# A change to a kernel

A Trainium2 kernel in Tile. Each change is traced through the code before it is run; then its result is given, and at the end why.

## The inputs

From the reference program:

~~~python
D_MODEL = 1024
BATCH = 1
SEQ = 1024
DEPTH = 1
CONV_DIM = D_MODEL
CONV_KERNEL = 31
SSM_EXPAND = 2
SSM_DIM = SSM_EXPAND * D_MODEL
SSM_HEAD_DIM = 64
SSM_HEADS = SSM_DIM // SSM_HEAD_DIM
SSM_GROUPS = 4
SSM_STATE = 128
SSM_CONV = 4
SSM_CHUNK = 128
SSM_BC = 2 * SSM_GROUPS * SSM_STATE
FFN_DIM = 2816
FFN_CONV = 3
DN_ALPHA = (2 * DEPTH) ** 0.25
DN_BETA = (8 * DEPTH) ** -0.25
LN_EPS = 1e-5
RMS_EPS = 1e-5
IN_SIZES = (2 * CONV_DIM, SSM_DIM, SSM_DIM + SSM_BC, SSM_HEADS, D_MODEL, D_MODEL)
IN_DIM = sum(IN_SIZES)
kernel_name = "hybrid_conformer_ssd_deepnorm"
_drawn_inputs = setup_inputs
def setup_inputs(seed: int = 0) -> dict:
    key = jax.random.key(seed)
    ks = jax.random.split(key, 32)
    f32 = jnp.float32
    nrm = lambda k, shape, s: (jax.random.normal(k, shape, f32) * s).astype(f32)
    gain = lambda k, shape: 1.0 + 0.05 * jax.random.normal(k, shape, f32)
    small = lambda k, shape: 0.02 * jax.random.normal(k, shape, f32)
    dt0 = jnp.exp(jax.random.uniform(ks[12], (DEPTH, SSM_HEADS), f32)
                  * (math.log(0.1) - math.log(0.001)) + math.log(0.001))
    return {
        "x": jax.random.normal(ks[0], (BATCH, SEQ, D_MODEL), f32),
        "ln_in_g": gain(ks[1], (D_MODEL,)),
        "ln_in_b": small(ks[2], (D_MODEL,)),
        "w_in": nrm(ks[3], (DEPTH, D_MODEL, IN_DIM), D_MODEL ** -0.5),
        "conv_dw_w": nrm(ks[4], (DEPTH, CONV_KERNEL, CONV_DIM), CONV_KERNEL ** -0.5),
        "conv_dw_b": small(ks[5], (DEPTH, CONV_DIM)),
        "conv_ln_g": gain(ks[6], (DEPTH, CONV_DIM)),
        "conv_ln_b": small(ks[7], (DEPTH, CONV_DIM)),
        "w_conv_out": nrm(ks[8], (DEPTH, CONV_DIM, D_MODEL), DN_BETA * CONV_DIM ** -0.5),
        "ssm_conv_w": nrm(ks[9], (DEPTH, SSM_CONV, SSM_DIM + SSM_BC), SSM_CONV ** -0.5),
        "ssm_conv_b": small(ks[10], (DEPTH, SSM_DIM + SSM_BC)),
        "ssm_dt_bias": dt0 + jnp.log(-jnp.expm1(-dt0)),
        "ssm_a_log": jnp.log(jax.random.uniform(ks[13], (DEPTH, SSM_HEADS), f32, 1.0, 16.0)),
        "ssm_d": gain(ks[14], (DEPTH, SSM_HEADS)),
        "ssm_norm_w": gain(ks[15], (DEPTH, SSM_DIM)),
        "w_ssm_out": nrm(ks[16], (DEPTH, SSM_DIM, D_MODEL), DN_BETA * SSM_DIM ** -0.5),
        "w_o": nrm(ks[17], (DEPTH, D_MODEL, D_MODEL), DN_BETA * D_MODEL ** -0.5),
        "ln1_g": gain(ks[18], (DEPTH, D_MODEL)),
        "ln1_b": small(ks[19], (DEPTH, D_MODEL)),
        "w_ffn_up": nrm(ks[20], (DEPTH, D_MODEL, 2 * FFN_DIM), DN_BETA * D_MODEL ** -0.5),
        "ffn_dw_w": nrm(ks[21], (DEPTH, FFN_CONV, 2 * FFN_DIM), FFN_CONV ** -0.5),
        "ffn_dw_b": small(ks[22], (DEPTH, 2 * FFN_DIM)),
        "w_ffn_down": nrm(ks[23], (DEPTH, FFN_DIM, D_MODEL), DN_BETA * FFN_DIM ** -0.5),
        "ln2_g": gain(ks[24], (DEPTH, D_MODEL)),
        "ln2_b": small(ks[25], (DEPTH, D_MODEL)),
    }
def setup_inputs(seed=0):
    import zlib
    import numpy as np
    out = dict(_drawn_inputs(seed))
    spreads = {}
    factors = {'ln_in_b': 2.68,
     'conv_dw_b': 8.0,
     'conv_ln_g': 8.0,
     'conv_ln_b': 43.425,
     'ssm_conv_b': 8.0,
     'ssm_d': 8.0,
     'ssm_norm_w': 6.706,
     'ln1_b': 2.833,
     'ffn_dw_b': 8.0,
     'ln2_b': 2.812}
    for name, (base, spread) in spreads.items():
        noise = np.random.default_rng([zlib.crc32(name.encode()), seed]).standard_normal(out[name].shape)
        drawn = base * np.exp(spread * noise) if base else spread * noise
        out[name] = __import__('jax').numpy.asarray(drawn.astype(out[name].dtype))
    for name, factor in factors.items():
        out[name] = (out[name] * factor).astype(out[name].dtype)
    return out
~~~

## The kernel

This version passes the check below. Parts that the changes do not touch are left out, as marked.

~~~python
from contextlib import ExitStack
import concourse.bass as bass
import concourse.tile as tile
from concourse import mybir
from concourse.masks import make_identity, make_lower_triangular, make_upper_triangular
from concourse._compat import with_exitstack
F32 = mybir.dt.float32
F32R = mybir.dt.float32r
AF = mybir.ActivationFunctionType
ALU = mybir.AluOpType
AX = mybir.AxisListType
PSUM = bass.MemoryType.PSUM
DRAM = bass.MemoryType.DRAM
P = 128
D = 1024
T = 1024
HALF = 512
KD = D // P
FF = 2816
NF = FF // P
KC = 31
HEADS = 32
GROUPS = 4
HP = 64
ALPHA = 2.0 ** 0.25
EPS = 1e-5
PC_DTB = 0
PC_CW = 1
PC_CB = PC_CW + 8 * KC
PC_LG = PC_CB + 8
PC_LB = PC_LG + 8
PC_SW = PC_LB + 8
PC_SB = PC_SW + 24 * 4
PC_FW = PC_SB + 24
PC_FB = PC_FW + 44 * 3
PC_SD = PC_FB + 44
PC_NW = PC_SD + 16
PC_N = PC_NW + 16
RW_ING, RW_INB, RW_1G, RW_1B, RW_2G, RW_2B = (i * D for i in range(6))
RW_AL = 6 * D
RW_N = RW_AL + HEADS
CT_A, CT_G, CT_X, CT_B, CT_C, CT_GA, CT_GB, CT_Z = 0, 8, 16, 32, 36, 40, 48, 56
CT_N = 72
class Parts(tuple):
    def __getitem__(self, at):
        return tuple.__getitem__(self, at[1])[(at[0], *at[2:])]
@with_exitstack
def kernel_body(
    ctx: ExitStack,
    tc: tile.TileContext,
    x: bass.AP,
    wcol: bass.AP,
    wdt: bass.AP,
    wconv: bass.AP,
    wssm: bass.AP,
    wo: bass.AP,
    wup: bass.AP,
    wdown: bass.AP,
    pcol: bass.AP,
    prow: bass.AP,
    gin: bass.AP,
    gcol: bass.AP,
    out: bass.AP,
):
    nc = tc.nc
    V, A, G, TE, SY = nc.vector, nc.scalar, nc.gpsimd, nc.tensor, nc.sync
    def pool(name, bufs=1, **kw):
        return tc.tile_pool(name=name, bufs=bufs, reuse_waits="tile", **kw)
    const = ctx.enter_context(tc.tile_pool(name="const", bufs=1))
    big = ctx.enter_context(tc.tile_pool(name="big", bufs=4))
    wst = ctx.enter_context(tc.tile_pool(name="wst", bufs=3))
    wsp = ctx.enter_context(tc.tile_pool(name="wsp", bufs=3))
    dram = ctx.enter_context(tc.tile_pool(name="scr", bufs=1, space=DRAM))
    pacc = ctx.enter_context(tc.tile_pool(name="pacc", bufs=4, space=PSUM))
    psm = ctx.enter_context(tc.tile_pool(name="psm", bufs=4, space=PSUM))
    n_ps = [0]
    def bank(which):
        n_ps[0] += 1
        pl, tag = (pacc, "acc") if which else (psm, "sm")
        return pl.tile([P, 512], F32, tag=tag, name=f"{tag}{n_ps[0]}")
    ident = const.tile([P, P], F32, name="ident")
    make_identity(nc, ident)
    state_stack = ExitStack()
    statep = state_stack.enter_context(pool("states", side="right"))
    upper = statep.tile([P, P], F32, name="upper")
    make_upper_triangular(nc, upper, 1.0, diag=True)
    later = statep.tile([P, P], F32, name="later")
    make_lower_triangular(nc, later, 1.0, diag=False)
    ones = statep.tile([P, P], F32, name="ones")
    V.memset(ones, 1.0)
    mean_w = const.tile([P, P], F32, name="mean_w")
    V.memset(mean_w, 1.0 / D)
    eps = const.tile([P, 1], F32, name="eps")
    V.memset(eps, EPS)
    quads = const.tile([P, HEADS], F32, name="quads")
    V.tensor_reduce(
        out=quads, in_=ident.rearrange("p (j h) -> p h j", j=4), axis=AX.X, op=ALU.add
    )
    pc = const.tile([P, PC_N + 80], F32, name="pc")
    a_log = statep.tile([P, HEADS], F32, name="a_log")
    u_halo = statep.tile([P, 24, 3], F32, name="u_halo")
    G.memset(u_halo, 0.0)
    v_halo = statep.tile([P, 8, KC - 1], F32, name="v_halo")
    G.memset(v_halo, 0.0)
    states = [statep.tile([P, HALF], F32, name=f"state{g}") for g in range(GROUPS)]
    dts = [statep.tile([P, 4, HEADS], F32, name=n) for n in ("dtv", "wds")]
    edc = statep.tile([P, 2, 4, HEADS], F32, name="edc")
    acs = statep.tile([P, 4, HEADS], F32, name="acs")
    h_scr = dram.tile([HALF, D], F32, name="h_scr")
    h1_scr = dram.tile([T, D], F32, name="h1_scr")
    first_scr = [dram.tile([2, P, HALF], F32, name=f"first_scr{j}") for j in range(NF)]
    NK = NF // 2
    b11_scr = [dram.tile([P, HALF], F32, name=f"b11_scr{k}") for k in range(NK)]
    t1_scr = [dram.tile([P, HALF], F32, name=f"t1_scr{k}") for k in range(NK)]
    b2_scr, t32_scr = (
        [dram.tile([P, T], F32, name=f"{n}_scr{k}") for k in range(NK)] for n in ("b2", "t32")
    )
    acs_scr = [dram.tile([P, P], F32, name=f"acs_scr{i}") for i in range(2)]
    nrm_scr = [dram.tile([4, P], F32, name=f"nrm_scr{i}") for i in range(2 * GROUPS)]
    c_scr = [dram.tile([8, P, HALF], F32, name=f"c_scr{i}") for i in range(2)]
    g_scr = [dram.tile([8, P, HALF], F32, name=f"g_scr{i}") for i in range(2)]
    low_scr = {
        ct: dram.tile([P, D], F32, name=f"low_scr{ct}")
# ... lines 124 to 126 left out
    y_scr = [dram.tile([8, P, HALF], F32, name=f"y_scr{i}") for i in range(2)]
    casts, los, exps = [], [], []
    def weights(src, name, keep=None, kept=None, sub=V):
        with tc.high_priority(offset=4000):
            st = wst.tile([P, D], F32, tag="st", name=f"st_{name}")
            SY.dma_start(st, src)
            w = wsp.tile([P, 2, D], F32R, tag="w", name=f"w_{name}")
            casts.append(A.copy(w[:, 0, :], st))
            if kept is not None:
                SY.dma_start(w[:, 1, :].bitcast(F32), kept)
            else:
                los.append(
                    sub.tensor_tensor(
                        out=w[:, 1, :], in0=st, in1=w[:, 0, :].bitcast(F32), op=ALU.subtract
                    )
                )
            if keep is not None:
                SY.dma_start(keep, w[:, 1, :].bitcast(F32))
        return w
    def col_weights(hh, ct, sub=V):
        scr = low_scr.get(ct)
        return weights(
            wcol[ct], f"c{hh}_{ct}", None if hh else scr, scr if hh else None, sub
        )
    def issue_after(later, earlier):
        tc.add_manual_dep(
            later.ins,
            earlier.ins.name,
            mybir.DependencyInfo(mybir.DependencyClass.NoSync, mybir.DependencyReason.DATA),
            reason="issue order",
        )
    def big_tile(name):
        return Parts(big.tile([P, KD, HALF], F32R, tag="big", name=f"{name}_{i}") for i in "hl")
    def mm3(ps, wa, xa, start, stop, more=False):
        TE.matmul(ps, wa(0), xa(0), start=start, stop=False, skip_group_check=more)
        TE.matmul(ps, wa(0), xa(1), start=False, stop=False, skip_group_check=more)
        TE.matmul(ps, wa(1), xa(0), start=False, stop=stop, skip_group_check=more)
    def project(ps, w, xs):
        for k in range(KD):
            mm3(
                ps,
                lambda i: w[:, i, k * P : (k + 1) * P],
                lambda i: xs[:, i, k, :],
                k == 0,
                k == KD - 1,
            )
    def split_to(dst, j, src):
        A.copy(dst[:, 0, j, :], src)
        V.tensor_tensor(
            out=dst[:, 1, j, :], in0=src, in1=dst[:, 0, j, :].bitcast(F32), op=ALU.subtract
        )
    def transpose_to(dst, src, t, k0, n):
        for q in range(0, n, 4):
            pt = bank(0)
            for i in range(4):
                TE.transpose(
                    pt[:, i * P : (i + 1) * P], src[:, (q + i) * P : (q + i + 1) * P], ident
                )
            pv = pt.rearrange("p (k t) -> p k t", k=4)
            hi = dst[:, 0, k0 + q : k0 + q + 4, t * P : (t + 1) * P]
            lo = dst[:, 1, k0 + q : k0 + q + 4, t * P : (t + 1) * P]
            A.copy(hi, pv)
            V.tensor_tensor(out=lo, in0=pv, in1=hi.bitcast(F32), op=ALU.subtract)
    def row(pl, start, n, name, tag=None, eng=SY):
        r = pl.tile([P, n], F32, tag=tag or name, name=name)
        eng.dma_start(r, prow[start : start + n].partition_broadcast(P))
        return r
    def ln_part(pl, t, st, q):
        return V.bn_stats(out=st[:, q, :], in_=t[:, q * 512 : (q + 1) * 512])
    def ln_stats(pl, tiles, name, sts=None, keep=None):
        n = len(tiles)
        if keep is None:
            mv = pl.tile([P, n, 2], F32, tag="ln_mv", bufs=2, name=f"mv_{name}")
            rs = pl.tile([P, n], F32, tag="ln_rs", bufs=2, name=f"rs_{name}")
        else:
            mv, rs = keep
        for i, t in enumerate(tiles):
            if sts:
                st = sts[i]
            else:
                st = pl.tile([P, 2, 6], F32, tag="ln_st", bufs=2, name=f"st_{name}{i}")
                for q in range(2):
                    part = ln_part(pl, t, st, q)
                    if keep is not None:
                        parts_of.append(part)
            aggr = V.bn_aggr(out=mv[:, i, :], in_=st)
            if keep is not None:
                aggrs.append(aggr)
        root = A.activation(out=rs, in_=mv[:, :, 1], func=AF.Sqrt, bias=eps)
        if keep is not None:
            in_order.append(root)
        V.reciprocal(out=rs, in_=rs)
        return mv, rs
    def ln_apply(t, mv, rs, i, g, b):
        one = V.scalar_tensor_tensor(
            out=t, in0=t, scalar=mv[:, i, 0:1], in1=g, op0=ALU.subtract, op1=ALU.mult
        )
        two = V.scalar_tensor_tensor(
            out=t, in0=t, scalar=rs[:, i : i + 1], in1=b, op0=ALU.mult, op1=ALU.add
        )
        return one, two
    def warm(n):
        with tc.high_priority(offset=6000):
            pt = bank(0)
            for i in range(n):
                q = i % 4 * P
                TE.transpose(pt[:, q : q + P], ident, ident)
    in_order, parts_of, offs, aggrs, lows = [], [], [], [], []
    in_norm = statep.tile([P, 16], F32, name="in_norm")
# ... lines 236 to 242 left out
    def ln_in_first():
        hT = big_tile("hT0")
        with pool("lnin0", side="right") as pl:
            xts = []
            gb = pl.tile([P, 2 * KD], F32, name="gb_col")
            with tc.high_priority(offset=6000):
                A.dma_start(gb, gcol)
            for t in range(4):
                with tc.high_priority(offset=6000 if t < 2 else 3500):
                    xt = pl.tile([P, D], F32, tag="x", bufs=4, name=f"x0_{t}")
                    SY.dma_start(xt, x[t * P : (t + 1) * P, :])
                    xts.append(xt)
            SY.dma_start(pc[:, :PC_N], pcol)
            SY.dma_start(a_log, prow[RW_AL : RW_AL + HEADS].partition_broadcast(P))
            for pair in range(2):
                with tc.high_priority(offset=3500 if pair else 6000):
                    pts = [bank(0).rearrange("p (k t) -> p k t", k=2) for _ in range(4)]
                    for i in range(2):
                        t = 2 * pair + i
                        mv, rs = ln_stats(pl, xts[t : t + 1], f"in0_{t}", keep=in_norms[t])
                        xh = pl.tile([P, D], F32, tag="xh", bufs=2, name=f"xh{t}")
# ... lines 264 to 272 left out
                        else:
                            off = pl.tile([P, 1], F32, name=f"off{t}")
                            offs.append(
                                V.scalar_tensor_tensor(
                                    out=off,
# ... lines 278 to 292 left out
                    f = pl.tile([P, KD, 2 * P], F32, tag="f", bufs=2, name=f"f{pair}")
                    for low in range(2):
                        for k in range(KD):
                            src = pts[k // 2][:, k % 2, :]
                            dst = f[:, k, :] if low else hT[:, 0, k, ts]
                            g, b = (gb[:, n + k : n + k + 1] for n in (0, KD))
                            if k % 2 or low > pair:
# ... lines 300 to 302 left out
                                if low:
                                    issue_after(by_act, last_hi)
                                    lows.append(by_act)
                            else:
                                by_dve = V.tensor_scalar(
                                    out=dst, in0=src, scalar1=g, scalar2=b, op0=ALU.mult, op1=ALU.add
                                )
                        last_hi = by_act
                    in_order.append(by_dve)
                    for q in range(0, KD, 4):
                        lo = V.tensor_tensor(
# ... lines 314 to 317 left out
                        )
                        in_order.append(lo)
        return hT
    def ln_in_second(pl, x3):
        hT = big_tile("hT1")
        gb = [pl.tile([P, D], F32, tag=tag, name=f"in1_{tag}") for tag in ("stats", "sq")]
        for i in range(2):
            G.dma_start(gb[i], gin[i])
        for t in range(4):
            xt = x3 if t == 3 else pl.tile([P, D], F32, tag=f"c{t}", name=f"x1_{t}")
# ... lines 328 to 333 left out
    def time_steps(pl, hh, ps):
        dtc = pl.tile([P, HALF], F32, tag="rstd", name=f"dtc{hh}")
        A.activation(out=dtc, in_=ps, func=AF.Identity, bias=pc[:, PC_DTB : PC_DTB + 1])
        pt = bank(0)
        for c in range(4):
            TE.matmul(
# ... lines 340 to 347 left out
        work = pl.tile([P, 8 * P], F32, tag="m", name=f"sp{hh}")
# ... lines 349 to 376 left out
        )
        pa = bank(0)
        for c in range(4):
            TE.matmul(
# ... lines 381 to 386 left out
        by_head = pl.tile([P, P], F32, tag="cbm", name=f"sp_rows{hh}")
        V.tensor_copy(by_head, pa[:, :P])
        SY.dma_start(acs_scr[hh], by_head)
        pe = bank(0)
        for i, m in enumerate((later, ones)):
            TE.matmul(pe[:, i * n : (i + 1) * n], m, a, start=True, stop=True)
        TE.transpose(pe[:, 2 * n : 3 * n], by_head, ident)
        V.tensor_copy(acs.rearrange("p c h -> p (c h)"), pe[:, 2 * n : 3 * n])
        ev = edc.rearrange("p i c h -> p (i c h)")
        A.activation(out=ev, in_=pe[:, : 2 * n], func=AF.Exp)
        V.tensor_mul(wds, dtv, edc[:, 0].rearrange("p c h -> p (c h)"))
    def column(hh, hT, ct):
        ps = bank(1)
        project(ps, col_weights(hh, ct), hT)
        return ps
    def dt_columns(hh, hT, behind=None):
        with tc.high_priority(offset=4000):
            st = wst.tile([P, D], F32, tag="st", name=f"st_dt{hh}")
            dt_w = st[:, : KD * HEADS].rearrange("p (k h) -> p k h", k=KD)
            SY.dma_start(dt_w, wdt)
        ps = bank(1)
        steps = [(r, i) for r in range(2) for i in range(2)]
        for n, (r, i) in enumerate(steps):
            for j in range(4):
                k = 4 * r + j
                mm = TE.matmul(
                    ps[j * HEADS : (j + 1) * HEADS, :],
                    dt_w[:, k, :],
                    hT[:, i, k, :].bitcast(F32),
                    start=n == 0,
                    stop=n == len(steps) - 1,
                    tile_position=(0, j * HEADS),
                )
                if behind is not None:
                    issue_after(mm, behind)
        return ps
    def first_columns(hh, hT, cts):
        if hh:
            return [dt_columns(hh, hT)] + [column(hh, hT, ct) for ct in cts]
        ws = [col_weights(hh, ct, sub) for ct, sub in zip(cts, (G, G, V))]
        _, root, hi, lo, lo_2, root_2, root_3 = in_order[:7]
# ... lines 428 to 436 left out
        issue_after(lo_2, offs[0])
        pss = [bank(1) for _ in cts]
        for q in range(2):
            ts = slice(q * 256, (q + 1) * 256)
            for n, (i, j) in enumerate(((0, 0), (1, 0), (0, 1))):
                steps = [(k, o) for k in range(KD) for o in range(3)]
                for k, o in steps if n != 1 else sorted(steps, key=lambda s: s[1]):
                    mm = TE.matmul(
                        pss[o][:, ts],
                        ws[o][:, i, k * P : (k + 1) * P],
                        hT[:, j, k, ts],
                        start=n == 0 and k == 0,
                        stop=n == 2 and k == KD - 1,
                    )
        return [dt_columns(hh, hT, mm)] + pss
    def conv4(pl, hh, ps, j, o=None):
        u = pl.tile([P, HALF + 3], F32, tag="u", bufs=3, name=f"u{hh}_{j}")
        if o is None:
            o = pl.tile([P, HALF], F32, tag="xbc", bufs=4, name=f"xbc{hh}_{j}")
        wc = PC_SW + j * 4
        A.copy(u[:, 3:], ps)
        A.copy(u[:, :3], u_halo[:, j, :])
        A.activation(out=o, in_=ps, func=AF.Identity, scale=pc[:, wc + 3 : wc + 4])
        for k in range(3):
            V.scalar_tensor_tensor(
                out=o,
                in0=u[:, k : k + HALF],
                scalar=pc[:, wc + k : wc + k + 1],
                in1=o,
                op0=ALU.mult,
# ... lines 467 to 472 left out
    def glu(pl, hh, hT, i):
        pa, pg = bank(1), bank(1)
        wa = col_weights(hh, CT_A + i)
        project(pa, wa, hT)
        wg = col_weights(hh, CT_G + i)
        project(pg, wg, hT)
        v = (statep if i & 2 else pl).tile(
            [P, HALF + KC - 1], F32, tag="v", bufs=2, name=f"v{hh}_{i}"
        )
        s = pl.tile([P, HALF], F32, tag="sig", name=f"sig{hh}_{i}")
        A.activation(out=s, in_=pg, func=AF.Sigmoid)
        A.copy(v[:, : KC - 1], v_halo[:, i, :])
        V.tensor_mul(v[:, KC - 1 :], pa, s)
        if hh == 0:
            A.copy(v_halo[:, i, :], v[:, HALF:])
        return v
    def conv31(pl, hh, vs):
        accs = {}
        for i, v in vs:
            wc = PC_CW + i * KC
            c = statep.tile([P, HALF], F32, tag="c", bufs=2, name=f"c{hh}_{i}")
            A.activation(
                out=c,
                in_=v[:, KC - 1 :],
                func=AF.Identity,
                scale=pc[:, wc + KC - 1 : wc + KC],
                bias=pc[:, PC_CB + i : PC_CB + i + 1],
            )
            accs[i] = c
        for k in range(KC - 1):
            for i, v in vs:
                wc = PC_CW + i * KC
                V.scalar_tensor_tensor(
                    out=accs[i],
                    in0=v[:, k : k + HALF],
                    scalar=pc[:, wc + k : wc + k + 1],
                    in1=accs[i],
                    op0=ALU.mult,
                    op1=ALU.add,
                )
        for i, _ in vs:
            if i < 6:
                SY.dma_start(c_scr[hh][i], accs[i])
        return accs
    def z_gate(pl, hh, hT, g):
        zs = pl.tile([P, 4, HALF], F32, tag="zs", bufs=2, name=f"zs{hh}_{g}")
        for i in range(4):
            silu = A.activation(
                out=zs[:, i, :], in_=column(hh, hT, CT_Z + 4 * g + i), func=AF.Silu
            )
            if g and i:
                issue_after(silu, exps[-1])
        return zs
    held = []
    def ssd_group(pl, hh, g, xT, BT, CT, zs):
        S = states[g]
        h8 = slice(8 * g, 8 * g + 8)
        def heads(t):
            return t.rearrange("p (h q) -> p h q", h=8)
        def per_head(t):
            return t.unsqueeze(2).to_broadcast([P, 8, HP])
        ssum = pl.tile([P, HALF], F32, tag="ssum", name=f"ssum{hh}_{g}")
        for c in range(4):
# ... lines 536 to 539 left out
            ab = pl.tile([P, 8, P], F32, tag="ab", name=f"ab{nm}")
            r = c * HEADS + 8 * g
            SY.dma_start(
                ab.rearrange("p h l -> p (h l)"),
                acs_scr[hh][r : r + 8, :].rearrange("h l -> (h l)").partition_broadcast(P),
            )
            px = bank(0)
            for i in range(4):
                TE.transpose(px[:, i * P : (i + 1) * P], xT[:, i, cs], ident)
            pb = bank(0)
            if not last:
                TE.transpose(pb[:, :P], BT[:, cs], ident)
            TE.matmul(pb[:, P : 2 * P], BT[:, cs], CT[:, cs], start=True, stop=True)
            m = pl.tile([P, 8, P], F32, tag="m", name=f"m{nm}")
            for h in range(8):
# ... lines 555 to 560 left out
                )
            exps.append(A.activation(out=m, in_=m, func=AF.Exp, scale=-1.0))
            if not first:
                ce = pl.tile([P, 8, P], F32, tag="ce", name=f"ce{nm}")
# ... lines 565 to 568 left out
            cbm = pl.tile([P, P], F32, tag="cbm", name=f"cbm{nm}")
            V.tensor_mul(cbm, pb[:, P : 2 * P], upper)
            xs = pl.tile([P, HALF], F32, tag="xs", name=f"xs{nm}")
# ... lines 572 to 574 left out
            if not last:
                xsd = pl.tile([P, HALF], F32, tag="xsd", name=f"xsd{nm}")
# ... lines 577 to 579 left out
                bt = pl.tile([P, P], F32, tag="bt", name=f"bt{nm}")
                A.copy(bt, pb[:, :P])
            V.tensor_tensor(out=m, in0=m, in1=cbm.unsqueeze(1).to_broadcast([P, 8, P]), op=ALU.mult)
            py = bank(0)
            for i in range(4):
                pair = [(2 * i + k, py[k * HP : (k + 1) * HP, i * P : (i + 1) * P]) for k in (0, 1)]
# ... lines 586 to 592 left out
            if not last:
                pn = bank(0)
                TE.matmul(pn, bt, xsd, start=True, stop=True)
                if first:
                    V.tensor_copy(S, pn)
                else:
                    V.tensor_tensor(
                        out=heads(S), in0=heads(S), in1=per_head(edc[:, 1, c, h8]), op=ALU.mult
# ... lines 601 to 615 left out
            sq = pl.tile([P, 4, P], F32, tag="sq", name=f"sq{nm}")
# ... lines 617 to 619 left out
        def scaled():
            rstd = pl.tile([P, HALF], F32, tag="rstd", name=f"rstd{hh}_{g}")
            rows = pl.tile([P, P], F32, tag="rows", name=f"rows{hh}_{g}")
            pv = bank(0)
            for j in range(4):
                TE.matmul(
# ... lines 626 to 637 left out
            for i in range(4):
# ... lines 639 to 646 left out
                )
                held.append(by_row)
        def parts(yT):
            ks = slice((g % 2) * 4, (g % 2) * 4 + 4)
            hi, lo = yT[:, 0, ks], yT[:, 1, ks]
            for n in (slice(0, 2), slice(2, 4)):
                A.copy(hi[:, n], xT[:, n])
                V.tensor_tensor(
                    out=lo[:, n], in0=xT[:, n], in1=hi[:, n].bitcast(F32), op=ALU.subtract
                )
        return scaled, parts
    def ssm_out_first(pl, hh, yT):
        for j in range(8):
            w = weights(wssm[j, 0], f"so{hh}_{j}")
            ps = bank(1)
            project(ps, w, yT)
            y = pl.tile([P, HALF], F32, tag="ya", bufs=2, name=f"ya{hh}_{j}")
            A.copy(y, ps)
            SY.dma_start(y_scr[hh][j], y)
    def gate_first(pl, hh, hT, js):
        for j in js:
            pg = bank(1)
            project(pg, col_weights(hh, CT_GA + j), hT)
            ga = pl.tile([P, HALF], F32, tag="ya", bufs=2, name=f"gt{hh}_{j}")
            A.activation(out=ga, in_=pg, func=AF.Sigmoid)
            SY.dma_start(g_scr[hh][j], ga)
    def mixers(hh, hT):
        pre = first_columns(hh, hT, (CT_B, CT_C, CT_X))
        with pool(f"mixers{hh}") as pl:
            time_steps(pl, hh, pre[0])
            scaled = parts = None
            for g in range(GROUPS):
                BT = conv4(pl, hh, column(hh, hT, CT_B + g) if g else pre[1], 16 + g)
                CT = conv4(pl, hh, column(hh, hT, CT_C + g) if g else pre[2], 20 + g)
                xT = pl.tile([P, 4, HALF], F32, tag="x4", bufs=2, name=f"x4_{hh}_{g}")
                for i in range(4):
                    j = 4 * g + i
                    conv4(pl, hh, column(hh, hT, CT_X + j) if j else pre[3], j, xT[:, i, :])
                zs = z_gate(pl, hh, hT, g)
                vs = [(i, glu(pl, hh, hT, i)) for i in (2 * g, 2 * g + 1)]
                if g:
                    scaled()
                if g == 1:
                    yT = big_tile(f"yT{hh}_0")
                if g in (1, 2):
                    parts(yT)
                split_2 = parts
                scaled, parts = ssd_group(pl, hh, g, xT, BT, CT, zs)
                if g == 3:
                    ssm_out_first(pl, hh, yT)
                    yT = big_tile(f"yT{hh}_2")
                    split_2(yT)
                    gate_first(pl, hh, hT, range(3))
                    scaled()
                    parts(yT)
                with tc.high_priority(offset=-1500):
                    accs = conv31(pl, hh, vs)
            gate_first(pl, hh, hT, range(3, 8))
        return yT, accs
    def combine(hh, hT, yT, accs):
        with pool(f"comb{hh}") as pl:
            gbs, sigmoids = [], []
            squares = pl.tile([P, 2, HALF], F32, tag="sq", name=f"csq{hh}")
            stats = pl.tile([P, 2, HALF], F32, tag="stats", name=f"stats{hh}")
            late, cs = [], []
            mean, var = stats[:, 0, :], stats[:, 1, :]
            def early_tiles():
                mb = [pl.tile([P, HALF], F32, tag=f"mb{j}", name=f"mb{hh}_{j}") for j in range(8)]
                late.extend(
                    pl.tile([P, D], F32, tag="c3", name=f"x1_{t}") for t in (3,) if not hh
                )
                pairs = [
                    pl.tile([P, 2, HALF], F32, tag=f"c{i}", name=f"cc{hh}_{i}") for i in range(3)
                ]
                with tc.high_priority(offset=5000):
                    for i in range(6):
                        G.dma_start(pairs[i // 2][:, i % 2, :], c_scr[hh][i])
                        cs.append(pairs[i // 2][:, i % 2, :])
                cs.extend(accs[i] for i in (6, 7))
                G.tensor_add(mean, cs[0], cs[1])
                for c in cs[2:]:
                    G.tensor_add(mean, mean, c)
                return mb
            def deviations():
                pm = bank(0)
                TE.matmul(pm, mean_w, mean, start=True, stop=True)
                for i, c in enumerate(cs):
                    V.tensor_tensor(out=c, in0=c, in1=pm, op=ALU.subtract)
                    if i == 0:
                        A.activation(out=var, in_=c, func=AF.Square)
                    else:
                        sq = squares[:, i % 2, :]
                        A.activation(out=sq, in_=c, func=AF.Square)
                        G.tensor_add(var, var, sq)
            def normed():
                pv = bank(0)
                TE.matmul(pv, mean_w, var, start=True, stop=True)
                A.activation(out=var, in_=pv, func=AF.Sqrt, bias=eps)
                V.reciprocal(out=var, in_=var)
                sT = pl.tile([P, 2, KD, HALF], F32R, tag="sT", name=f"sT{hh}")
# ... lines 747 to 757 left out
            def gate():
                j = len(gbs)
                pg = bank(1)
                project(pg, weights(wcol[CT_GB + j], f"gb{hh}_{j}"), hT)
                gb = pl.tile([P, HALF], F32, tag="gate", bufs=3, name=f"gb{hh}_{j}")
                sigmoids.append((len(casts), A.activation(out=gb, in_=pg, func=AF.Sigmoid)))
                gbs.append(gb)
            gate()
            while held:
                issue_after(held.pop(), los[-1])
            mb = None
            for j in range(8):
                if j < 7:
                    gate()
                ya = pl.tile([P, HALF], F32, tag="yb", bufs=2, name=f"yb{hh}_{j}")
                SY.dma_start(ya, y_scr[hh][j])
                if mb is None:
                    mb = early_tiles()
                ps = bank(1)
                project(ps, weights(wssm[j, 1], f"sp{hh}_{j}"), yT)
                for n, sigmoid in sigmoids:
# ... lines 779 to 788 left out
            for j in range(8):
                ga = pl.tile([P, HALF], F32, tag="gate", bufs=3, name=f"gl{hh}_{j}")
                SY.dma_start(ga, g_scr[hh][j])
                ps = bank(1)
                project(ps, weights(wconv[j], f"co{hh}_{j}"), sT)
                V.tensor_mul(ga, ga, ps)
                V.tensor_add(mb[j], mb[j], ga)
                split_to(mixT, j, mb[j])
            return mixT, None if hh else ln_in_second(pl, late[0])
    def out_proj(pl, rs, hh, mixT):
        gb = [pl.tile([P, D], F32, name=n) for n in ("in_g", "in_b")]
        SY.dma_start(gb[0], gin[0])
        for t in range(4):
            SY.dma_start(rs[t], x[t * P : (t + 1) * P, :])
            if t == 0:
                SY.dma_start(gb[1], gin[1])
        g = row(pl, RW_1G, D, "ln1_g")
        b = row(pl, RW_1B, D, "ln1_b")
        late = []
        for q in range(2):
            cs = slice(q * HALF, (q + 1) * HALF)
            for r, (mv, rstd) in zip(rs, in_norms):
                steps = ln_apply(r[:, cs], mv, rstd, 0, gb[0][:, cs], gb[1][:, cs])
                if q:
                    late.extend(steps)
        sts = [pl.tile([P, 2, 6], F32, name=f"st_o{hh}_{t}") for t in range(4)]
        for q in range(2):
            pss = [bank(1) for _ in range(4)]
            for kp in range(4):
                w = weights(wo[q, kp], f"wo{hh}_{q}_{kp}")
                for t in range(4):
                    for k in range(2):
                        mm3(
                            pss[t],
                            lambda i: mixT[:, i, 2 * kp + k, t * P : (t + 1) * P],
                            lambda i: w[:, i, k * HALF : (k + 1) * HALF],
                            kp == 0 and k == 0,
                            kp == 3 and k == 1,
                        )
            while q and late:
                issue_after(late.pop(), los[-1])
            for t in range(4):
                r = rs[t][:, q * HALF : (q + 1) * HALF]
                V.scalar_tensor_tensor(
                    out=r, in0=r, scalar=ALPHA, in1=pss[t], op0=ALU.mult, op1=ALU.add
                )
                ln_part(pl, rs[t], sts[t], q)
        for t in range(4):
            mv, rstd = ln_stats(pl, rs[t : t + 1], f"o{hh}_{t}", sts[t : t + 1])
            ln_apply(rs[t], mv, rstd, 0, g, b)
    def out_proj_pairs(pl, rs, mixT, g, b, done, behind):
        for t in range(4):
            SY.dma_start(rs[t], h_scr[t * P : (t + 1) * P, :])
        for pair in range(2):
            ts = (2 * pair, 2 * pair + 1)
            pss = {(t, q): bank(1) for t in ts for q in range(2)}
            for kp in range(4):
                for q in range(2):
# ... lines 847 to 849 left out
                    for t in ts:
                        for k in range(2):
                            mm3(
                                pss[t, q],
                                lambda i: mixT[:, i, 2 * kp + k, t * P : (t + 1) * P],
                                lambda i: w[:, i, k * HALF : (k + 1) * HALF],
# ... lines 856 to 858 left out
            for t in ts:
                for q in range(2):
                    r = rs[t][:, q * HALF : (q + 1) * HALF]
                    V.scalar_tensor_tensor(
                        out=r, in0=r, scalar=ALPHA, in1=pss[t, q], op0=ALU.mult, op1=ALU.add
                    )
            for t in ts:
# ... lines 866 to 868 left out
    def product(ps, w, xs, first):
        for k in range(4):
            mm3(
                ps,
                lambda i: w(i)[:, k * P : (k + 1) * P],
                lambda i: xs(i)[:, k, :],
                first and k == 0,
                k == 3,
                not first,
            )
    def split_pair(pl, src, name, n=D, bufs=None, tag="w"):
        w = pl.tile([P, 2, n], F32R, tag=tag, bufs=bufs, name=f"w_{name}")
        A.copy(w[:, 0, :], src)
        V.tensor_tensor(out=w[:, 1, :], in0=src, in1=w[:, 0, :].bitcast(F32), op=ALU.subtract)
        return w
    def ffn_blocks(tp, qp, mixT):
        g, b = row(tp, RW_1G, D, "ln1_g"), row(tp, RW_1B, D, "ln1_b")
        rows = [tp.tile([P, D], F32, tag="row", bufs=3, name=f"r{t}") for t in range(4)]
        for t in range(4):
            SY.dma_start(rows[t], h1_scr[t * P : (t + 1) * P, :])
        def by_channels(r):
            pv = []
            for q in range(2):
                pt = bank(0)
                for i in range(4):
                    c = (4 * q + i) * P
                    TE.transpose(pt[:, i * P : (i + 1) * P], r[:, c : c + P], ident)
                pv.append(pt.rearrange("p (k t) -> p k t", k=4))
            return pv
        def parts(dst, src):
            A.copy(dst(0), src)
            V.tensor_tensor(out=dst(1), in0=src, in1=dst(0).bitcast(F32), op=ALU.subtract)
        b1 = big_tile("h1b1")
        raw = tp.tile([P, KD, HALF], F32, name="h1raw")
        raws = []
        for t in range(4):
            ts = slice(t * P, (t + 1) * P)
            for q, pv in enumerate(by_channels(rows[t])):
                ks = slice(4 * q, 4 * q + 4)
                parts(lambda i: b1[:, i, ks, ts], pv)
                raws.append(A.copy(raw[:, ks, ts], pv))
        sums = [qp.tile([P, 2, 4, HALF], F32R, name=f"h1s{i}") for i in (1, 2, 3)]
        rest = [tp.tile([P, D], F32, tag="row", bufs=3, name=f"r{4 + t}") for t in range(4)]
        b2, kept = [], []
        def block_sums(t):
            SY.dma_start(h1_scr[HALF + t * P : HALF + (t + 1) * P, :], rest[t])
            e = V if t == 3 else G
            ts = slice(t * P, (t + 1) * P)
            b12, b22 = by_channels(rest[t])
            t0, t1, t2 = (
                tp.tile([P, 4, P], F32, tag=f"ts{i}", bufs=n, name=f"ts{i}_{t}")
# ... lines 920 to 928 left out
            e.tensor_tensor(out=t2, in0=raw[:, 4:8, ts], in1=t2, op=ALU.add)
            kept.append((ts, t0, t2))
            if t >= 2:
                if not b2:
                    b2.append(big_tile("h1b2"))
                for ks, t3, t4 in kept:
                    parts(lambda i: b2[0][:, i, 0:4, ks], t3)
# ... lines 936 to 947 left out
    def up_first(qp, bl, j):
        w = weights(wup[2 * j], f"ue{j}")
        ps = bank(1)
        for q, block in enumerate(("b11", "b21")):
            product(ps, lambda i: w[:, i, q * HALF : (q + 1) * HALF], bl[block], q == 0)
            f = qp.tile([P, HALF], F32, tag="first", bufs=4, name=f"first{q}_{j}")
            A.copy(f, ps)
            A.dma_start(first_scr[j][q], f)
    def up_weights(upp, j):
        with tc.high_priority(offset=2000):
            r1, r2 = (
                wst.tile([P, D], F32, tag="st", name=f"r{n}{j}")
                if j % 2 or not j
                else upp.tile([P, D], F32, tag="raw", bufs=2, name=f"r{n}{j}")
                for n in "ab"
            )
            SY.dma_start(r1, wup[2 * j])
            SY.dma_start(r2, wup[2 * j + 1])
            a11, a12, a21, a22 = r1[:, :HALF], r1[:, HALF:], r2[:, :HALF], r2[:, HALF:]
            s3 = upp.tile([P, HALF], F32, tag="s3", name=f"s3_{j}")
# ... lines 968 to 976 left out
    def up_rest(upp, bl, j, before):
        w24, w10, w3 = up_weights(upp, j)
        ug, uv = (
            upp.tile([P, T + 32], F32, tag="u", bufs=3, name=f"f{n}{j}") for n in ("ug", "uv")
        )
        s = upp.tile([P, HALF], F32, tag="s", bufs=2, name=f"s{j}")
        SY.dma_start(s, first_scr[j][0])
        SY.dma_start(ug[:, 2 : 2 + HALF], first_scr[j][1])
        G.memset(ug[:, :2], 0.0)
        G.memset(uv[:, :2], 0.0)
        ps, pz = bank(0), bank(0)
        early, late = slice(2, 2 + HALF), slice(2 + HALF, 2 + T)
        seeded = j > 1
# ... lines 990 to 1005 left out
        for jj, u in ((j, ug), (NF + j, uv)):
            o = upp.tile([P, T], F32, tag="o", bufs=3, name=f"fo{jj}")
            wc = PC_FW + 3 * jj
            A.activation(
                out=o, in_=u[:, 2 : 2 + T], func=AF.Identity, scale=pc[:, wc + 2 : wc + 3]
            )
            for k in range(2):
                V.scalar_tensor_tensor(
                    out=o,
                    in0=u[:, k : k + T],
                    scalar=pc[:, wc + k : wc + k + 1],
                    in1=o,
                    op0=ALU.mult,
                    op1=ALU.add,
                )
            os.append(o)
        og, ov = os
        A.activation(out=og, in_=og, func=AF.Silu, bias=pc[:, PC_FB + j : PC_FB + j + 1])
# ... lines 1024 to 1032 left out
        if j < NK:
            stores.append(G.dma_start(b11_scr[j], ov[:, early]))
            return ov
        G.dma_start(b2_scr[j - NK], ov)
# ... lines 1037 to 1042 left out
    def down(upp, dp):
        LAST = 8
        X, Y = [bank(1) for _ in range(4)], [bank(0) for _ in range(4)]
        def flat_big(name, dtype=F32):
            t = big.tile([P, KD, HALF], dtype, tag="big", name=name)
            return t.rearrange("p k t -> p (k t)")
        def blocks(t):
            return [t[:, k * HALF : (k + 1) * HALF] for k in range(KD)]
# ... lines 1051 to 1054 left out
        c4 = [
            more_c3[k - 4] if 7 <= k < 9 else dp.tile([P, HALF], F32, name=f"c4_{k}")
            for k in range(NK - 1)
        ]
        c4.append(upp.tile([P, HALF], F32, tag="s3", name="c4_last"))
        rs = [r[:, t * D : (t + 1) * D] for r in (rows03, rows47) for t in range(4)]
        sts = {t: dp.tile([P, 2, 6], F32, name=f"st_f{t}") for t in range(4, 8)}
        g, b = (dp.tile([P, D], F32, name=n) for n in ("ln2_g", "ln2_b"))
        first_own = dp.tile([P, 2, D], F32R, tag="w", bufs=3, name="w_dn_own")
        def load_row(t):
            i = G.dma_start(rs[t], h1_scr[t * P : (t + 1) * P, :])
            if t >= 4:
                issue_after(i, others[-1])
        for t in range(4):
            load_row(t)
        def load_norm():
            for r, start in ((g, RW_2G), (b, RW_2B)):
                i = G.dma_start(r, prow[start : start + D].partition_broadcast(P))
                issue_after(i, others[-1])
        E, L = slice(0, HALF), slice(HALF, D)
        def add(dst, x, y):
            V.tensor_tensor(out=dst, in0=x, in1=y, op=ALU.add)
        n_steps, n_raw = 0, 0
        def raw(name):
            nonlocal n_raw
            n_raw += 1
            pl, tag, bufs = ((wst, "st", 3), (upp, "raw", 2))[n_raw % 5 in (1, 3)]
            return pl.tile([P, D], F32, tag=tag, bufs=bufs, name=f"{name}_{n_raw}")
        last, others, kept = [], [], {}
        def load(p, k):
# ... lines 1085 to 1095 left out
            with tc.high_priority(offset=4000):
                st = raw("dr")
                w_st = st[:, E]
                SY.dma_start(st[:, L], x)
                w_of = (a11, a12, a22, None, a21, a22, None)[p]
                if w_of is not None:
                    SY.dma_start(w_st, w_of)
                o_of = (a21, a22, None, None, a22, t32_scr[k][:, L], None)[p]
                if o_of is not None:
                    other = dp.tile([P, HALF], F32, tag="other", bufs=4, name=f"do{p}_{k}")
                    others.append(G.dma_start(other, o_of))
                    if len(others) == 4:
                        issue_after(stores[-1], others[-1])
# ... lines 1109 to 1117 left out
                elif p == 5:
                    add(st[:, L], st[:, L], other)
                else:
                    w_st = c4[k]
                if p == 6 and k >= NK - 4:
# ... lines 1123 to 1128 left out
                else:
                    own = n_steps % 2 and n_steps > 2
                    w = (dp if own else wsp).tile(
                        [P, 2, D], F32R, tag="w", bufs=3, name=f"w_dn{p}_{k}"
                    ) if n_steps != 3 else first_own
                cuts = ((slice(0, D), st),) if w_st is not c3[k] and w_st is not c4[k] else (
                    (E, w_st), (L, st[:, L])
                )
# ... lines 1137 to 1143 left out
        def block(ps, w, t, first, k):
            mm3(
                ps,
                lambda i: w[:, i, HALF + t * P : HALF + (t + 1) * P],
                lambda i: w[:, i, :HALF],
                first and k == 0,
                k == NK - 1,
                not first,
            )
        def own(ps, r, cs, op):
            V.scalar_tensor_tensor(out=r[:, cs], in0=r[:, cs], scalar=ALPHA, in1=ps, op0=ALU.mult, op1=op)
        def more(ps, r, cs, op):
            V.tensor_tensor(out=r[:, cs], in0=r[:, cs], in1=ps, op=op)
        def one(t):
            own(X[t], rs[t], E, ALU.add)
        def two(t):
            more(Y[t], rs[t], E, ALU.add)
        def six(t):
            own(X[t], rs[t], L, ALU.subtract)
        def seven(t):
            own(Y[t], rs[4 + t], L, ALU.add)
        def five(t):
            more(X[t], rs[4 + t], L, ALU.subtract)
            ln_part(dp, rs[4 + t], sts[4 + t], 1)
        def four(t):
            more(Y[t], rs[t], L, ALU.add)
            ln_out(upp, t, rs[t], g, b)
        def three(t):
            own(X[t], rs[4 + t], E, ALU.add)
            ln_part(dp, rs[4 + t], sts[4 + t], 0)
            ln_out(upp, 4 + t, rs[4 + t], g, b, sts[4 + t])
# ... lines 1175 to 1183 left out
        for p, (banks, first, then) in enumerate(products):
            end = NK - LAST if p == 6 else NK
            for k in range(end):
                w = load(p, k)
# ... lines 1188 to 1200 left out
    def ln_out(dp, t, r, g, b, st=None):
        halves = [slice(q * HALF, (q + 1) * HALF) for q in range(2)]
        with tc.high_priority(offset=200 if t == 7 else 0):
# ... lines 1204 to 1206 left out
            else:
                sums = dp.tile([P, 3], F32, tag="ln_sums", bufs=2, name=f"sums_f{t}")
                mean, op, square, rstd = sums[:, 0:1], ALU.add, sums[:, 1:2], sums[:, 2:3]
                out_of = dp.tile([P, T + 32], F32, tag="u", bufs=3, name=f"sq_f{t}")
# ... lines 1211 to 1216 left out
            for cs in halves:
                V.scalar_tensor_tensor(
                    out=r[:, cs], in0=r[:, cs], scalar=mean, in1=g[:, cs], op0=op, op1=ALU.mult
                )
                V.scalar_tensor_tensor(
                    out=r[:, cs], in0=r[:, cs], scalar=rstd, in1=b[:, cs], op0=ALU.mult, op1=ALU.add
                )
                SY.dma_start(out[t * P : (t + 1) * P, cs], r[:, cs])
    warm(46)
    hT = ln_in_first()
    yT, accs = mixers(0, hT)
    mixT, hT = combine(0, hT, yT, accs)
    with pool("rows0") as pl:
        rs = [pl.tile([P, D], F32, name=f"r0_{t}") for t in range(4)]
        out_proj(pl, rs, 0, mixT)
        for t in range(4):
            SY.dma_start(h1_scr[t * P : (t + 1) * P, :], rs[t])
    yT, accs = mixers(1, hT)
    mixT, _ = combine(1, hT, yT, accs)
    state_stack.close()
    ffn_stack = ExitStack()
    qp = ffn_stack.enter_context(pool("ffq", side="right"))
    with pool("trans") as tp:
        bl = ffn_blocks(tp, qp, mixT)
    n_first = 0
    def firsts_to(n):
        nonlocal n_first
        while n_first < min(n, NF):
            up_first(qp, bl, n_first)
            n_first += 1
    LEAD = 8
    firsts_to(LEAD)
    upp = ctx.enter_context(pool("up"))
    before = None
    for j in range(NF):
        firsts_to(LEAD + (j + 1) * (NF - LEAD) // (NF - 1))
        before = up_rest(upp, bl, j, before)
    ffn_stack.close()
    dp = ctx.enter_context(pool("down", side="right"))
    down(upp, dp)
_OUT = "out_0_dram"
# ... lines 1258 to 1260 left out
    def cols(w):
        n = w.shape[1] // P
        return w.reshape(w.shape[0] // P, P, n, P).transpose(2, 1, 0, 3)
    def flat(w):
        return np.ascontiguousarray(w).reshape(*w.shape[:-2], w.shape[-2] * w.shape[-1])
# ... lines 1266 to 1270 left out
    def rows(w, n):
        kt = w.shape[0] // P
        return flat(w.reshape(kt // 2, 2, P, n, HALF).transpose(3, 0, 2, 1, 4))
    def chan(v):
        return v.reshape(*v.shape[:-1], v.shape[-1] // P, P)
    def taps(w):
        c = chan(w)
        return c.transpose(2, 1, 0).reshape(P, -1)
# ... lines 1279 to 1324 left out
def kernel(**inputs):
# ... lines 1326 to 1329 left out
    args = [
        nc.dram_tensor(k, v.shape, mybir.dt.from_np(v.dtype), kind="ExternalInput").ap()
        for k, v in arrays.items()
    ]
    args.append(nc.dram_tensor(_OUT, (T, D), F32, kind="ExternalOutput").ap())
# ... lines 1335 to 1339 left out
~~~

## The check

Each version is built for the chip and then run in the instruction-level simulator with its race detector on. The run must end, and the outputs must be finite and agree with the reference within bounds. A version can fail by a data race, a semaphore race, a deadlock, NaN or inf, wrong values, a read of memory that it has not written, or a refusal by the build. The simulator fills memory that was never written with NaN and refuses most reads of bytes that still belong to an earlier tile. Tile gives a tile its slot at its first write; tiles of one tag take their slots in the order in which the code first writes them, while other ready work may be reordered; a deadlock over slots is found when the kernel is built.

## Change 1, to the kernel above

~~~diff
--- before.py
+++ after.py
@@ -71,12 +71,14 @@
     wst = ctx.enter_context(tc.tile_pool(name="wst", bufs=3))
     wsp = ctx.enter_context(tc.tile_pool(name="wsp", bufs=3))
     dram = ctx.enter_context(tc.tile_pool(name="scr", bufs=1, space=DRAM))
-    pacc = ctx.enter_context(tc.tile_pool(name="pacc", bufs=4, space=PSUM))
     psm = ctx.enter_context(tc.tile_pool(name="psm", bufs=4, space=PSUM))
+    mixers_psum = ExitStack()
+    pacc = [mixers_psum.enter_context(pool("pacc", 3, space=PSUM))]
+    pconv = mixers_psum.enter_context(pool("pconv", 1, space=PSUM))
     n_ps = [0]
     def bank(which):
         n_ps[0] += 1
-        pl, tag = (pacc, "acc") if which else (psm, "sm")
+        pl, tag = (pacc[-1], "acc") if which else (psm, "sm")
         return pl.tile([P, 512], F32, tag=tag, name=f"{tag}{n_ps[0]}")
     ident = const.tile([P, P], F32, name="ident")
     make_identity(nc, ident)
@@ -491,28 +493,26 @@
         for i, v in vs:
             wc = PC_CW + i * KC
             c = statep.tile([P, HALF], F32, tag="c", bufs=2, name=f"c{hh}_{i}")
+            acc = pconv.tile([P, HALF], F32, tag="acc", name=f"conv{hh}_{i}")
             A.activation(
-                out=c,
+                out=acc,
                 in_=v[:, KC - 1 :],
                 func=AF.Identity,
                 scale=pc[:, wc + KC - 1 : wc + KC],
                 bias=pc[:, PC_CB + i : PC_CB + i + 1],
             )
-            accs[i] = c
-        for k in range(KC - 1):
-            for i, v in vs:
-                wc = PC_CW + i * KC
+            for k in range(KC - 1):
                 V.scalar_tensor_tensor(
-                    out=accs[i],
+                    out=acc if k < KC - 2 else c,
                     in0=v[:, k : k + HALF],
                     scalar=pc[:, wc + k : wc + k + 1],
-                    in1=accs[i],
+                    in1=acc,
                     op0=ALU.mult,
                     op1=ALU.add,
                 )
-        for i, _ in vs:
+            accs[i] = c
             if i < 6:
-                SY.dma_start(c_scr[hh][i], accs[i])
+                SY.dma_start(c_scr[hh][i], c)
         return accs
     def z_gate(pl, hh, hT, g):
         zs = pl.tile([P, 4, HALF], F32, tag="zs", bufs=2, name=f"zs{hh}_{g}")
@@ -1234,6 +1234,8 @@
     yT, accs = mixers(1, hT)
     mixT, _ = combine(1, hT, yT, accs)
     state_stack.close()
+    mixers_psum.close()
+    pacc.append(ctx.enter_context(pool("pacc4", 4, space=PSUM)))
     ffn_stack = ExitStack()
     qp = ffn_stack.enter_context(pool("ffq", side="right"))
     with pool("trans") as tp:
~~~

### Trace

1. The diff, hunk by hunk.
 - Pool setup: `pacc` (4 banks, held by `ctx`) becomes a list holding a 3-slot pool. `pconv`, a 1-slot PSUM pool, is added. Both sit in the new `mixers_psum` stack, entered after `psm`.
 - `bank(which)`: true now takes a tile of tag `acc` from `pacc[-1]`.
 - `conv31`: the running sum moves from SBUF `c` to the PSUM tile `acc` of `pconv`. The loop runs one channel block at a time, and the last tap writes `c`. The store to `c_scr` moves inside the loop.
 - After `combine(1, ...)`: `mixers_psum.close()`, then a 4-slot pool `pacc4` is appended.

2. PSUM space. A `[P, 512]` F32 tile is 2048 bytes per partition, one bank. Before: 4 + 4 = 8. After: `psm` 4 + `pacc` 3 + `pconv` 1 = 8. After the close: `psm` 4 + `pacc4` 4 = 8. `psm` is entered before the two closed pools, so what is closed is the top of the PSUM stack. `pool` is defined above its first use, and its second positional parameter is `bufs`. This fits the 8 banks.

3. Operands in `conv31`. ScalarE writes fp32 to PSUM. VectorE reads `v` from SBUF, the `[P, 1]` scalar from SBUF and `acc` from PSUM, and writes fp32. The Trainium skill's page "PSUM — Partial Sum Buffer" allows at most one PSUM tensor input per VectorE instruction and 4-byte writes. Here there is one PSUM tensor input, and every dtype is F32. Legal.

4. Values in `conv31`. The activation writes tap 30 plus bias to `acc`. k = 0 reads and writes `acc`; k = 15 does the same; k = 28 is the last with k < KC - 2 = 29 and writes `acc`. k = 29 reads `acc` and writes `c`. That makes 30 taps plus the activation, 31 in all, in the same order as before for each block. `c` is first written at k = 29 over all 512 columns, and the DMA for i < 6 follows it. `accs[6]` and `accs[7]` still reach `combine`. Arithmetic is unchanged.

5. Can the single `pconv` slot lock? For g = 0, block 0's tile is released by its k = 29 step, and block 1's activation then takes the slot. Block 0's chain needs `v`, `pc` and a `c` slot. Old `c` tiles are released by their store, or by the uses of blocks 6 and 7 in `combine`, none of which needs a later `pconv` tile. For g = 3, blocks 6 and 7 run through the same slot in turn. The chain advances.

6. Does `first_columns` with hh = 0 survive three `acc` slots? `pss = [bank(1) for _ in cts]` takes three, and `dt_columns` asks for a fourth. Its first matmul needs one of them released. `pre[1]` is read in `conv4` by `A.copy(u[:, 3:], ps)` and the activation into `o`. The printed operands are `u`, `pc` and `xbc` tiles, with no value from `time_steps`. Those reads can be taken as ready work while the dt matmuls wait, after which the slot passes on. Some of `conv4` is left out, but the printed reads of `ps` need nothing of dt. No cycle shows here.

7. With hh = 1, dt takes the first slot, CT_B the second and CT_C the third, and CT_X waits for one. The activation into `dtc` reads dt's bank and needs only `pc` and its own slot. It releases the bank and CT_X proceeds. `glu` holds two banks, `pa` and `pg`; each `z_gate` column needs one. These fit in three.

8. `combine` calls `gate()` and the `wssm` product with one bank each. Each is released by a sigmoid or by an elementwise step; part of this is left out. `ssm_out_first` and `gate_first` also use one bank per trip. Nothing printed needs four open at once.

9. `out_proj` is called with hh = 0 in `rows0`, after `combine(0)` and before `mixers(1)`. `pacc.append(...)` comes only after `combine(1)`, so `bank(1)` here still draws from the 3-slot pool. The lines are `pss = [bank(1) for _ in range(4)]`, then for kp in 0..3 one `w = weights(wo[q, kp], ...)`, and for t in 0..3 `mm3(pss[t], ...)`. Accumulation starts at kp = 0, k = 0 and stops at kp = 3, k = 1. All four banks are therefore open through the kp loop.

10. First trip by hand, q = 0, kp = 0. `pss[0]`, `pss[1]` and `pss[2]` are first written and take the three `acc` slots once earlier tiles are gone. `pss[3]` is first written at t = 3 and needs a fourth. A slot comes free only when one of `pss[0..2]` has had its last reader, the `V.scalar_tensor_tensor` with `in1=pss[t]`. That reader follows the kp = 3 matmuls into the same bank.

11. Could reordering save it, as in step 6? Suppose the scheduler sets aside the t = 3 matmuls and runs kp = 1, 2, 3 for t = 0..2. Each kp needs its own weight tile, `wsp.tile([P, 2, D], F32R, tag="w", ...)`, in a pool of `bufs=3`. The kp = 0 tile has a pending reader, the matmul into `pss[3]` at t = 3. The kp = 1 and kp = 2 tiles have the same kind of pending reader. They hold all three `w` slots.

12. The kp = 3 tile is first written by `A.copy(w[:, 0, :], st)` and needs a fourth `w` slot. The full cycle:
 - `pss[3]`'s first write waits for the release of `pss[0]`, `pss[1]` or `pss[2]`.
 - That release waits for the kp = 3 matmuls and the V read after them.
 - Those matmuls wait for the kp = 3 weight tile.
 - That tile waits for the kp = 0, 1 or 2 weight tile to be released.
 - Each of those waits for its t = 3 matmuls into `pss[3]`.
 No other tile can stand in: `psm` and `pconv` are separate pools, and `weights` takes its `w` tile only from `wsp`. Every order of ready work ends here. The old 4-slot `pacc` gave `pss[3]` a slot at once.

13. Remaining places. `out_proj_pairs` also opens four banks, for two t and two q. If `ffn_blocks` or anything else after the append calls it, `pacc4` has four slots. `down` opens `X` with four `bank(1)` and `Y` with four `psm` tiles, likewise after the append. The handover of banks from `pacc` and `pconv` to `pacc4` goes through pool release tracking; it lies after the cycle and is not reached.

14. Weighing. The `conv31` rewrite is legal and keeps its values, and the four-bank openings in `first_columns` can drain. The cycle in `out_proj` between three `acc` slots and three `w` slots does not depend on timing, so it comes first on every schedule. The forecast is a slot deadlock, found while the kernel is being scheduled at build.

Verdict before the run: it deadlocks (chance of passing: 3 in 100).

### Result

The version deadlocked.

~~~text
DeadlockException: Deadlock detected!
Tile v1_6_8713 (needed by I-8716, InstTensorCopy from kernel.py::486) is waiting for a slot of tag 'v' of pool 'states' (bufs=2); all of that tag's slots are held by v1_2_7085, v1_3_7150.
Tile w_wo0_0_3_5608 (needed by I-5609, InstTensorCopy from kernel.py::136) is waiting for a slot of tag 'w' of pool 'wsp' (bufs=3); all of that tag's slots are held by w_wo0_0_0_5521, w_wo0_0_1_5550, w_wo0_0_2_5579.
Tile st_wo0_1_2_5705 (needed by I-5706, InstDMACopy from kernel.py::134) is waiting for a slot of tag 'st' of pool 'wst' (bufs=3); all of that tag's slots are held by st_wo0_0_3_5606, st_wo0_1_0_5647, st_wo0_1_1_5676.
Tile acc191_5518 (needed by I-5542, InstMatmult from kernel.py::163) is waiting for a slot of tag 'acc' of pool 'pacc' (bufs=3); all of that tag's slots are held by acc188_5515, acc189_5516, acc190_5517.
If the tiles on a line above must be live at the same time, raise bufs= for their tag or give some of them another tag.
  line 1337, in kernel: with tile.TileContext(nc, schedule_with_timeline_sim=True) as tc:
~~~

## Trying a fix

Steps 9 to 12 found it. acc191_5518 is the fourth bank; acc188 to acc190 hold `pacc`'s three slots, and w_wo0_0_3_5608 waits behind three `wsp` tiles. A repair must supply a fourth bank before `pacc4`; `psm` has one, sparing `pconv`.

~~~diff
--- before.py
+++ after.py
@@ -814,5 +814,5 @@
         sts = [pl.tile([P, 2, 6], F32, name=f"st_o{hh}_{t}") for t in range(4)]
         for q in range(2):
-            pss = [bank(1) for _ in range(4)]
+            pss = [bank(t < 3) for t in range(4)]
             for kp in range(4):
                 w = weights(wo[q, kp], f"wo{hh}_{q}_{kp}")
~~~

Each trip now needs three `acc` slots and one of four `sm` slots, so every weight tile can be read and released in code order. PSUM stays at 8 banks. The first matmul into the `sm` bank has start=True over all 512 columns. The remaining risks are the four openings of `first_columns` at hh = 1, where dt's bank can drain early, and the untested handover to `pacc4`. Neither shows a cycle, so a pass is favoured. Chance of passing: 82 in 100.

The patched version passed the check.

The pass confirms the cure: four banks can be live, and step 7's order at hh = 1 and the handover to `pacc4` also hold in the check. The patched version was not run on a chip. "A repair must supply a fourth bank" is too strong: opening fewer accumulations at once would do too. The patch keeps the whole change but gives up one `psm` bank while `out_proj` accumulates. `first_columns` still opens four `acc` tiles and relies on reordering.

## Why change 1 failed

The deciding rule, that a tile waits until a slot of its tag is released, is in the message. Four `acc` slots protected the kp loop of `out_proj` in the passing kernel: each `pss` tile had its own, so each weight tile could be read out and released. The `st` line follows from the wait for a `w` slot, and the `v` line is likely downstream too, as the `glu` projections need `acc` banks.

On a chip. The build stops while the instructions are being ordered, so no program exists and nothing reaches a chip.

The trace in hindsight. Steps 9 to 12 decided it: the call made before the append, four accumulations open across kp, three `acc` slots, and three `w` slots that shut the way round. They hold.

The first result settles step 6 for hh = 0: slots of a tag go out in code order, so `out_proj` holding all three means the earlier `acc` tiles drained. That step, like step 8, leaned on partly left-out code. Step 7 for hh = 1, and the handover to `pacc4` in step 13, lie behind the deadlock; the pass of the patched version bears both out.

To carry over. When a change takes a slot from a shared PSUM pool, find every caller that draws from it until the pool is replaced, and count the accumulations each keeps open together. If there are too many, check whether the weight tiles that would let other work run ahead have slots enough.
